# A change to a kernel

A Trainium2 kernel in Tile. Each change is traced through the code before it is run; then its result is given, and at the end why.

## The inputs

From the reference program:

~~~python
D_MODEL = 1024
BATCH = 1
SEQ = 2048
DEPTH = 1
DEC_BATCH = 8
DEC_SEQ = 16
PAST_LEN = 128
CHUNK = 64
GDN_HEADS = 4
GDN_HEAD_DIM = 128
GDN_WIDTH = GDN_HEADS * GDN_HEAD_DIM
SC_WIDTH = D_MODEL - GDN_WIDTH
GDN_CONV = 4
SC_CONV = 3
D_FF = -(-8 * D_MODEL // (3 * 256)) * 256
EPS = 1e-6
OFF_QKV = 3 * GDN_WIDTH
OFF_Z = OFF_QKV + GDN_WIDTH
OFF_B = OFF_Z + GDN_HEADS
OFF_A = OFF_B + GDN_HEADS
OFF_SB = OFF_A + SC_WIDTH
OFF_SC = OFF_SB + SC_WIDTH
IN_DIM = OFF_SC + SC_WIDTH
kernel_name = 'hybrid_gdn_shortconv_stream_step'
_drawn_inputs = setup_inputs
def setup_inputs(seed: int = 0) -> dict:
    key = jax.random.key(seed)
    ks = jax.random.split(key, 24)
    f32 = jnp.float32
    def nrm(k, shape, scale):
        return jax.random.normal(k, shape, f32) * scale
    def gain(k, shape):
        return 1.0 + 0.02 * jax.random.normal(k, shape, f32)
    dt = jnp.exp(jax.random.uniform(ks[9], (DEPTH, GDN_HEADS), f32, np.log(1e-3), np.log(1e-1)))
    return {
        'x_prompt': nrm(ks[0], (BATCH, SEQ, D_MODEL), 1.0),
        'x_sample': nrm(ks[1], (DEC_BATCH, DEC_SEQ, D_MODEL), 1.0),
        'cache_gdn_conv': nrm(ks[2], (DEPTH, DEC_BATCH, GDN_CONV - 1, 3 * GDN_WIDTH), 1.0),
        'state_gdn': nrm(ks[3], (DEPTH, DEC_BATCH, GDN_HEADS, GDN_HEAD_DIM, GDN_HEAD_DIM), 0.05),
        'cache_sc_conv': nrm(ks[4], (DEPTH, DEC_BATCH, SC_CONV - 1, SC_WIDTH), 1.0),
        'norm_mix_pre': gain(ks[5], (DEPTH, D_MODEL)),
        'w_in': nrm(ks[6], (DEPTH, D_MODEL, IN_DIM), D_MODEL ** -0.5),
        'conv_qkv_w': nrm(ks[7], (DEPTH, GDN_CONV, 3 * GDN_WIDTH), GDN_CONV ** -0.5),
        'a_log': jnp.log(jax.random.uniform(ks[8], (DEPTH, GDN_HEADS), f32, 1.0, 16.0)),
        'dt_bias': dt + jnp.log(-jnp.expm1(-dt)),
        'gdn_norm_w': gain(ks[10], (DEPTH, GDN_HEAD_DIM)),
        'conv_sc_w': nrm(ks[11], (DEPTH, SC_CONV, SC_WIDTH), SC_CONV ** -0.5),
        'w_o': nrm(ks[12], (DEPTH, D_MODEL, D_MODEL), D_MODEL ** -0.5),
        'norm_mix_post': gain(ks[13], (DEPTH, D_MODEL)),
        'norm_ffn_pre': gain(ks[14], (DEPTH, D_MODEL)),
        'w_gate': nrm(ks[15], (DEPTH, D_MODEL, D_FF), D_MODEL ** -0.5),
        'w_up': nrm(ks[16], (DEPTH, D_MODEL, D_FF), D_MODEL ** -0.5),
        'w_down': nrm(ks[17], (DEPTH, D_FF, D_MODEL), D_FF ** -0.5),
        'norm_ffn_post': gain(ks[18], (DEPTH, D_MODEL)),
    }
def setup_inputs(seed=0):
    import zlib
    import numpy as np
    out = dict(_drawn_inputs(seed))
    spreads = {}
    factors = {'gdn_norm_w': 5.744, 'norm_mix_post': 3.327, 'norm_ffn_pre': 3.429, 'norm_ffn_post': 5.037}
    for name, (base, spread) in spreads.items():
        noise = np.random.default_rng([zlib.crc32(name.encode()), seed]).standard_normal(out[name].shape)
        drawn = base * np.exp(spread * noise) if base else spread * noise
        out[name] = __import__('jax').numpy.asarray(drawn.astype(out[name].dtype))
    for name, factor in factors.items():
        out[name] = (out[name] * factor).astype(out[name].dtype)
    return out
~~~

## The kernel

This version passes the check below. Parts that the changes do not touch are left out, as marked.

~~~python
from contextlib import ExitStack
import numpy as np
import concourse.bass as bass
import concourse.tile as tile
from concourse import mybir
from concourse._compat import with_exitstack
F32 = mybir.dt.float32
F32R = mybir.dt.float32r
BF16 = mybir.dt.bfloat16
AF = mybir.ActivationFunctionType
ALU = mybir.AluOpType
PSUM = bass.MemoryType.PSUM
DRAM = bass.MemoryType.DRAM
P = 128
D = 1024
KD = D // P
H = 4
DFF = 2816
NF = DFF // P
NT = 17
SAMPLE = 16
NS = 8
LS = 16
EPS = 1e-6
NEG = -1.0e30
GROUPS = [[0, 1, 16], [2, 3, 4], [5, 6, 7], [8, 9, 10], [11, 12, 13], [14, 15]]
MAXT = max(len(g) for g in GROUPS)
W1 = MAXT * P
TLS = True
O_SPLIT = 14
NPD, NPT, NPG = 3, 2, 2
NR, NKV = 3, 3
NWB = 12
NDA = 6
NDR = 4
NWE = 2
NSP = 2
NDW = 21
FGROUPS = [list(range(0, 6)), list(range(6, 12)), list(range(12, 17))]
FPLACE = {t: (gi, i) for gi, g in enumerate(FGROUPS) for i, t in enumerate(g)}
FCHUNKS = [range(0, 4), range(4, 8), range(8, 12), range(12, 16), range(16, 22)]
FCH = {f: (ch, kk) for ch, c in enumerate(FCHUNKS) for kk, f in enumerate(c)}
CONSTS = {"ident": (0, 128), "ones": (128, 256), "tri_p": (256, 384), "tri_s": (384, 512),
          "blk_s": (512, 640), "smask": (640, 648), "neg_p": (648, 776), "neg_s": (776, 904)}
NCONST = 904
def shape_constants():
    c = np.zeros((P, NCONST), np.float32)
    i = np.arange(P)
    c[:, 0:128] = np.eye(P)
    c[:, 128:256] = 1.0
    c[:, 256:384] = i[:, None] <= i[None, :]
    same = (i[:, None] // LS) == (i[None, :] // LS)
    c[:, 384:512] = same & (i[:, None] <= i[None, :])
    c[:, 512:640] = same
    c[:, 648:776] = np.where(c[:, 256:384] > 0, 0.0, NEG)
    c[:, 776:904] = np.where(c[:, 384:512] > 0, 0.0, NEG)
    c[:, 640:648] = (i[:, None] // LS) == np.arange(NS)[None, :]
    return c
# ... lines 59 to 87 left out
):
    nc = tc.nc
    V, A, G, T = nc.vector, nc.scalar, nc.gpsimd, nc.tensor
    const = ctx.enter_context(tc.tile_pool(name="const", bufs=1))
    dram = ctx.enter_context(tc.tile_pool(name="dram", bufs=1, space=DRAM))
    mixd = [dram.tile([P, KD, P], F32, name=f"mixd{t}") for t in range(NT)]
    wsplit = [dram.tile([P, 2, KD, P], F32, name=f"wsplit{j}") for j in range(28)]
    hTd = [dram.tile([P, KD, len(g) * P], F32, name=f"hTd{gi}") for gi, g in enumerate(FGROUPS)]
    partd = [[dram.tile([len(g) // 2, P, 7, len(c) // 2, P], F32, name=f"partd{gi}_{ch}") for ch, c in enumerate(FCHUNKS)]
             for gi, g in enumerate(FGROUPS)]
    lastd = [dram.tile([P, 2, len(c) // 2, P], F32, name=f"lastd{ch}") for ch, c in enumerate(FCHUNKS)]
    fsplit = [dram.tile([P, 7, 2, 512], F32, name=f"fsplit{f}") for f in range(NF)]
    x2d = [dram.tile([P, D], F32, name=f"x2d{t}") for t in range(NT)]
    cst = const.tile([P, NCONST], F32, name="cst")
    nc.scalar.dma_start(out=cst[:, 0:256], in_=consts[:, 0:256])
    late = lambda: nc.scalar.dma_start(out=cst[:, 256:], in_=consts[:, 256:])
    ident, ones, tri_p, tri_s, blk_s, smask, neg_p, neg_s = (cst[:, a:b] for a, b in CONSTS.values())
    vec = const.tile([P, 17], F32, name="vec")
# ... lines 106 to 109 left out
    neghalf = const.tile([P, 4 * MAXT], F32, name="neghalf")
    V.memset(neghalf, -0.5)
    def rstd(small, ss, n, scale, eps, tag):
        m = small.tile([P, n], F32, tag=tag + "m", name=tag + "m")
        V.tensor_scalar(out=m, in0=ss, scalar1=scale, scalar2=eps, op0=ALU.mult, op1=ALU.add)
        r = small.tile([P, n], F32, tag=tag + "r", name=tag + "r")
        G.tensor_tensor(out=r, in0=m, in1=neghalf[:, :n], op=ALU.pow)
        return r
    def mm3(ps, pairs):
        n = len(pairs)
        for i, (l, r) in enumerate(pairs):
            T.matmul(ps, l, r, start=(i == 0), stop=(i == n - 1))
    ps_o = ExitStack()
    ps_p = ctx.enter_context(ExitStack())
    with ExitStack() as ph:
        psd = ps_p.enter_context(tc.tile_pool(name="psd", bufs=NPD, space=PSUM))
        pst = ps_p.enter_context(tc.tile_pool(name="pst", bufs=NPT, space=PSUM))
        gp = ph.enter_context(tc.tile_pool(name="gdn", bufs=1))
        wk = ph.enter_context(tc.tile_pool(name="wk", bufs=1))
        small = ph.enter_context(tc.tile_pool(name="small", bufs=2))
        def obank():
            return pso.tile([P, 512], F32, tag="o", name="obank")
        def tbank():
            return pst.tile([P, 512], F32, tag="t", name="tbank")
        def bank():
            return psg.tile([P, 512], F32, tag="g", name="gbank")
        S = gp.tile([P, H, P], F32, tag="S", name="S_init", bufs=2)
        V.memset(S, 0.0)
        junk = gp.tile([P, D // 2], BF16, name="junk")
        junkv = gp.tile([P, D // 2], BF16, name="junkv")
        junkq = gp.tile([P, P], BF16, name="junkq")
        junko = gp.tile([P, P], BF16, name="junko")
        inner = ph.enter_context(ExitStack())
        psg = inner.enter_context(tc.tile_pool(name="psg", bufs=NPG, space=PSUM))
        pso = inner.enter_context(tc.tile_pool(name="pso", bufs=8 - NPD - NPT - NPG, space=PSUM))
        dp = inner.enter_context(tc.tile_pool(name="dp", bufs=1))
        hp = inner.enter_context(tc.tile_pool(name="hp", bufs=KD + 3))
        wp = inner.enter_context(tc.tile_pool(name="wp", bufs=2))
        cp = inner.enter_context(tc.tile_pool(name="cp", bufs=2))
        def spread(r, n):
            c = n * P
            rg = small.tile([P, W1], F32, tag="rg", name="rg", bufs=1)
            V.tensor_mul(rg[:, :c].rearrange("p (t i) -> p t i", t=n), ident.unsqueeze(1).broadcast_to([P, n, P]),
                         r.unsqueeze(2).broadcast_to([P, n, P]))
            ps = tbank()
            T.matmul(ps[:, :c], ones, rg[:, :c], start=True, stop=True)
            rb = small.tile([P, W1], F32, tag="rb", name="rb", bufs=1)
            A.copy(rb[:, :c], ps[:, :c])
            return rb
        def x_prep(tiles):
            n = len(tiles)
            c = n * P
            ss = small.tile([P, MAXT], F32, tag="xss", name="xss")
            s2 = small.tile([P, MAXT], F32, tag="xs2", name="xs2")
            for i, t in enumerate(tiles):
                for q in range(2):
                    xt = cp.tile([P, D // 2], F32, tag="x", name="xt")
# ... lines 167 to 176 left out
            for k in range(KD):
                xk = cp.tile([P, W1], F32, tag="xk", name="xk", bufs=3)
# ... lines 179 to 181 left out
                h = hp.tile([P, W1], F32R, tag="hi", name="hi")
                l = hp.tile([P, W1], F32R, tag="lo", name="lo")
# ... lines 184 to 189 left out
        def x_first(tiles):
# ... lines 191 to 194 left out
            for k in range(KD):
                raw = ubuf[k] if k < len(ubuf) else gp.tile([P, H, P], F32, tag="dt", name="dt", bufs=2 * MAXT)
# ... lines 197 to 199 left out
                xk = cp.tile([P, W1], F32, tag="xk", name="xk", bufs=3)
# ... lines 201 to 212 left out
            for k in range(KD):
                raw = raws[k]
                V.tensor_mul(raw, raw, rb[:, :c])
                l = hp.tile([P, W1], F32R, tag="lo", name="lo")
                h = hp.tile([P, W1], F32R, tag="hi", name="hi")
# ... lines 218 to 223 left out
        def gate_prep(tiles, hi, lo):
# ... lines 225 to 228 left out
            mm3(ps[:16, :c], [(wba[:, k, :], v[k][:, :c]) for k in range(KD) for v in (hi, lo)])
            bsb = small.tile([16, W1], F32, tag="bsb", name="bsb", bufs=1)
            A.activation(bsb[:, :c], ps[:16, :c], AF.Identity, scale=gsct[:, 0:1], bias=gbia[:, 0:1])
            ps = tbank()
            for i in range(n):
                T.transpose(ps[:, i * 16:(i + 1) * 16], bsb[:, i * P:(i + 1) * P], ident[:16, :16])
            def sm(nm, w=4 * MAXT):
                return small.tile([P, w], F32, tag=nm, name=nm)
            m = n * 8
            yv, mx, ab, e, u, l, cr, ru, sp = (sm(nm, 8 * MAXT) for nm in
                                               ("yv", "mx", "ab", "ee", "uu", "ll", "cr", "ru", "sp"))
            ps3 = ps[:, :16 * n].rearrange("p (t c) -> p t c", c=16)
            y3 = yv[:, :m].rearrange("p (t c) -> p t c", c=8)
            V.tensor_copy(y3, ps3[:, :, 0:8])
            V.tensor_add(y3, y3, ps3[:, :, 8:16])
            V.tensor_scalar_max(mx[:, :m], yv[:, :m], 0.0)
            V.scalar_tensor_tensor(ab[:, :m], yv[:, :m], -1.0, yv[:, :m], op0=ALU.mult, op1=ALU.max)
            A.activation(e[:, :m], ab[:, :m], AF.Exp, scale=-1.0)
            V.tensor_scalar_add(u[:, :m], e[:, :m], 1.0)
# ... lines 248 to 282 left out
            rw = small.tile([4 * MAXT, P], F32, tag="rw", name="rw", bufs=1)
            V.tensor_scalar_mul(rw[:m], ps[:m, :P], -1.0)
            grow = dram.tile([4 * MAXT, P], F32, name=f"grow{tiles[0]}")
            nc.scalar.dma_start(out=grow[:m], in_=rw[:m])
            dts = []
            for i, t in enumerate(tiles):
                dt = gp.tile([P, H, P], F32, tag="dt", name="dt", bufs=2 * MAXT)
# ... lines 290 to 297 left out
        def weights(j, gi):
            w2 = wp.tile([P, 2, KD, P], F32R, tag="w2", name="w2", bufs=3)
# ... lines 300 to 304 left out
            for q in range(2):
                c = slice(4 * q, 4 * q + 4)
                wr = wp.tile([P, KD // 2, P], F32, tag="wr", name="wr", bufs=3)
# ... lines 308 to 315 left out
        def project(j, hi, lo, c):
            jj, wh, wl = pending.pop(0)
            assert jj == j
            ps = psd.tile([P, 512], F32, tag="d", name="dbank")
            pairs = []
            for k in range(KD):
                pairs += [(wh[:, k, :], hi[k][:, :c]), (wh[:, k, :], lo[k][:, :c]), (wl[:, k, :], hi[k][:, :c])]
            mm3(ps[:, :c], pairs)
            fetch()
            return ps
        order = [(j, gi) for gi in range(len(GROUPS)) for j in range(28)]
        pending = []
        def fetch():
            if order:
                j, gi = order.pop(0)
                pending.append((j, *weights(j, gi)))
        def taps(acc, raw, w, n, cols):
            for d in range(n - 1):
                V.scalar_tensor_tensor(acc, raw(d), w[:, d:d + 1], acc, op0=ALU.mult, op1=ALU.add)
        def conv_qkv(tiles, ci, ps, dst):
# ... lines 336 to 340 left out
            acc = cp.tile([P, W1], F32, tag="acc", name="acc", bufs=3)
            if npr:
                R = cp.tile([P, 3 + W1], F32, tag="R", name="R", bufs=NR)
# ... lines 344 to 348 left out
            if npr < n:
                Rs = cp.tile([P, NS, 3 + LS], F32, tag="Rs", name="Rs")
# ... lines 351 to 356 left out
        def sumsq(ps, n, nm):
            ss = small.tile([P, n], F32, tag=nm, name=nm)
            for i in range(n):
                A.activation(junkq, ps[:, i * P:(i + 1) * P], AF.Square, accum_out=ss[:, i:i + 1])
            return ss
        def qkv_stage(tiles, hi, lo, gt, pool):
            n = len(tiles)
            c = n * P
            kt = pool.tile([P, H, MAXT, P], F32, tag="kt", name="kt")
            vt = pool.tile([P, H, MAXT, P], F32, tag="vt", name="vt")
            kT, qT, ssq = [], [], []
            sb = gt["sb"].rearrange("p (t h) -> p t h", h=H)
            for h in range(H):
                raw = cp.tile([P, W1], F32, tag="kvT", name="kraw", bufs=NKV)
# ... lines 371 to 382 left out
                o = pool.tile([P, W1], F32, tag="kT", name="kT", bufs=H)
                A.copy(o[:, :c], ps[:, :c])
                kT.append(o)
            for h in range(H):
                raw = cp.tile([P, W1], F32, tag="kvT", name="vraw", bufs=NKV)
# ... lines 388 to 393 left out
            for h in range(H):
                o = pool.tile([P, W1], F32, tag="qT", name="qT", bufs=H)
# ... lines 396 to 402 left out
        def z_stage(tiles, hi, lo, gt):
            c = len(tiles) * P
            sz = gp.tile([P, H, W1], F32, tag="sz", name="sz")
            for h in range(H):
                ps = project(12 + h, hi, lo, c)
                A.activation(sz[:, h, :c], ps[:, :c], AF.Silu)
            gt["sz"] = sz
        def sc_stage(tiles, hi, lo):
# ... lines 411 to 414 left out
            for b in range(4):
                w = scw[:, b, :]
                pC = project(16 + 3 * b, hi, lo, c)
                cs = cp.tile([P, W1], F32, tag="cs", name="cs")
                A.copy(cs[:, :c], pC[:, :c])
                pH = project(17 + 3 * b, hi, lo, c)
                acc = cp.tile([P, W1], F32, tag="acc", name="acc", bufs=3)
                if npr:
                    u = cp.tile([P, 3 + W1], F32, tag="R", name="u", bufs=NR)
# ... lines 424 to 428 left out
                if npr < n:
                    us = cp.tile([P, NS, 3 + LS], F32, tag="Rs", name="us")
# ... lines 431 to 437 left out
                yo = cp.tile([P, W1], F32, tag="cs", name="yo")
# ... lines 439 to 441 left out
        def pair_stage(tiles, gi, gt):
            n = len(tiles)
            sa = dram.tile([MAXT, 4, H, 32, 32], F32, name=f"sa{gi}")
            sT = dram.tile([MAXT, 4, H, 32, 32], F32, name=f"sT{gi}")
            sU = dram.tile([MAXT, 4, H, 32, 32], F32, name=f"sU{gi}")
            gt["AU"], gt["QK"] = [], gt["dt"]
            for i in range(n):
# ... lines 449 to 454 left out
                au = gp.tile([P, H, P], F32, tag="AU", name="AU", bufs=MAXT)
# ... lines 456 to 462 left out
            As = wk.tile([P, NS * (P + LS)], F32, tag="As", name="As")[:, :1024].rearrange("p (j i) -> p j i", j=32)
            Ts = wk.tile([P, NS * (P + LS)], F32, tag="Ts", name="Ts")[:, :1024].rearrange("p (j i) -> p j i", j=32)
            nc.sync.dma_start(out=As[:m], in_=sa[:n].rearrange("t b h j i -> (t b h) j i"))
            V.memset(Ts[:m], 0.0)
            V.memset(Ts[:m].rearrange("p i j -> p (i j)")[:, 0:1024:33], 1.0)
            for j in range(31):
                pr = wk.tile([P, 256], F32, tag="pr", name="pr")
# ... lines 470 to 478 left out
        def level_stage(tiles, gt):
            gt["U"] = []
            for i, t in enumerate(tiles):
                s = t == SAMPLE
                U = ubuf[MAXT] if s else ubuf[i]
# ... lines 484 to 493 left out
                xs = wk.tile([P, H, 64], F32, tag="xs", name="xs")
# ... lines 495 to 516 left out
                xs = wk.tile([P, H, 64], F32, tag="xs", name="xs")
# ... lines 518 to 522 left out
        h4 = lambda a: a.rearrange("p (h d) -> p h d", h=H)
        def bc(a):
            return a.unsqueeze(2).broadcast_to([P, H, P])
        def out_stage(t, i, o, gt):
            sso = small.tile([P, H], F32, tag="sso", name="sso")
            for h in range(H):
                A.activation(junko, o[:, h, :], AF.Square, accum_out=sso[:, h:h + 1])
            e = small.tile([P, H], F32, tag="sqe", name="sqe")
            for h in range(H):
                V.tensor_scalar(out=e[:, h:h + 1], in0=gt["ssq"][h][:, i:i + 1], scalar1=EPS, scalar2=P * P * EPS,
                                op0=ALU.add, op1=ALU.mult)
            V.tensor_add(e, e, sso)
            f = rstd(small, e, H, 1.0 / P, 0.0, "of")
            V.tensor_mul(o, o, bc(f))
            ps = obank()
            for h in range(H):
                T.transpose(ps[:, h * P:(h + 1) * P], o[:, h, :], ident)
            ot = wk.tile([P, H, P], F32, tag="ot", name="ot")
            V.scalar_tensor_tensor(ot, h4(ps), g_hd, gt["sz"][:, :, i * P:(i + 1) * P], op0=ALU.mult, op1=ALU.mult)
            nc.scalar.dma_start(out=mixd[t][:, 0:4, :], in_=ot)
        def chunk_stage(t, i, gt, S):
# ... lines 544 to 548 left out
            r = wk.tile([P, H, P], F32, tag="r", name="r")
# ... lines 550 to 552 left out
            U = gt["U"][i]
            for h in range(H):
                T.matmul(ps[:, h * P:(h + 1) * P], U[:, h, :], r[:, h, :], start=True, stop=True)
            yt = wk.tile([P, H, P], F32, tag="yt", name="yt")
            A.copy(yt, h4(ps))
            kl = wk.tile([P, H, P], F32, tag="kl", name="kl")
# ... lines 559 to 562 left out
            Sn = gp.tile([P, H, P], F32, tag="S", name="S", bufs=2)
# ... lines 564 to 569 left out
            o = wk.tile([P, H, P], F32, tag="o", name="o")
# ... lines 571 to 577 left out
        def sample_stage(t, i, gt):
            c0, c1 = i * P, (i + 1) * P
            kz = wk.tile([P, NS * (P + LS)], F32, tag="As", name="kz").rearrange("p (s x) -> p s x", s=NS)
            qz = wk.tile([P, NS * (P + LS)], F32, tag="Ts", name="qz").rearrange("p (s x) -> p s x", s=NS)
            G.memset(kz, 0.0)
            G.memset(qz, 0.0)
            kl = wk.tile([P, H, P], F32, tag="kl", name="kls")
            G.tensor_tensor(out=kl, in0=gt["kt"][:, :, i, :], in1=bc(gt["tl"][:, 4 * i:4 * i + 4]), op=ALU.mult)
            neG = small.tile([P, H], F32, tag="neG", name="neG")
            V.tensor_scalar_mul(neG, gt["eG"][:, 4 * i:4 * i + 4], -1.0)
            r = wk.tile([P, H, P], F32, tag="r", name="rs")
            yt = wk.tile([P, H, P], F32, tag="yt", name="yts")
            o = wk.tile([P, H, P], F32, tag="o", name="os")
            for h in range(H):
                st = wk.tile([P, NS, P], F32, tag="st", name="st", bufs=2)
                tc.keep_in_program_order(nc.sync.dma_start(out=st, in_=state[:, h].rearrange("s k v -> k s v")))
                G.tensor_copy(kz[:, :, 0:LS], gt["kT"][h][:, c0:c1].rearrange("p (s l) -> p s l", s=NS))
                G.tensor_copy(qz[:, :, 0:LS], gt["qT"][h][:, c0:c1].rearrange("p (s l) -> p s l", s=NS))
                kf, qf = kz.rearrange("p s x -> p (s x)"), qz.rearrange("p s x -> p (s x)")
                psk, psq = bank(), bank()
                for s in range(NS):
                    T.matmul(psk[:, :P], kf[:, s * P:(s + 1) * P], st[:, s, :], start=(s == 0), stop=(s == NS - 1))
                for s in range(NS):
                    T.matmul(psq[:, :P], qf[:, s * P:(s + 1) * P], st[:, s, :], start=(s == 0), stop=(s == NS - 1))
                V.scalar_tensor_tensor(r[:, h, :], psk[:, :P], neG[:, h:h + 1], gt["vt"][:, h, i, :],
                                       op0=ALU.mult, op1=ALU.add)
                V.tensor_scalar_mul(o[:, h, :], psq[:, :P], gt["eG"][:, 4 * i + h:4 * i + h + 1])
                ps = bank()
                T.matmul(ps[:, :P], gt["U"][i][:, h, :], r[:, h, :], start=True, stop=True)
                A.copy(yt[:, h, :], ps[:, :P])
                ps = bank()
                T.matmul(ps[:, :P], gt["QK"][i][:, h, :], yt[:, h, :], start=True, stop=True)
                V.tensor_add(o[:, h, :], o[:, h, :], ps[:, :P])
                for q in range(2):
                    ye = wk.tile([P, 4, P], F32, tag="ye", name="ye")
                    V.tensor_mul(ye, yt[:, h, :].unsqueeze(1).broadcast_to([P, 4, P]), bc(smask[:, 4 * q:4 * q + 4]))
                    ps = bank()
                    T.matmul(ps, kl[:, h, :], ye.rearrange("p s v -> p (s v)"), start=True, stop=True)
                    sq = st[:, 4 * q:4 * q + 4, :]
                    V.tensor_mul(sq, sq, bc(gt["eLs"][:, NS * h + 4 * q:NS * h + 4 * q + 4]))
                    V.tensor_add(sq, sq, h4(ps))
                nc.scalar.dma_start(out=state_s[:, h].rearrange("s k v -> k s v"), in_=st)
            out_stage(t, i, o, gt)
        ubuf = [gp.tile([P, H, P], F32, name=f"ubuf{i}") for i in range(MAXT + 1)]
        hi, lo = x_first(GROUPS[0])
        fetch()
        late()
        cw = gp.tile([P, 12, 4], F32, name="cw")
        scw = gp.tile([P, 4, 3], F32, name="scw")
        nc.scalar.dma_start(out=cw, in_=conv_w)
        nc.scalar.dma_start(out=scw, in_=sc_w)
        cch = gp.tile([P, 12, NS, 3], F32, name="cch")
        sch = gp.tile([P, 4, NS, 2], F32, name="sch")
        nc.scalar.dma_start(out=cch, in_=cache_c)
        nc.scalar.dma_start(out=sch, in_=cache_s)
        hist = gp.tile([P, 12, 3], F32, name="hist")
        shist = gp.tile([P, 4, 2], F32, name="shist")
        G.memset(hist, 0.0)
        G.memset(shist, 0.0)
        al = gp.tile([P, 4], F32, name="al")
        nega = gp.tile([P, 4], F32, name="nega")
# ... lines 639 to 641 left out
        gsct = gp.tile([16, 1], F32, name="gsct")
        nc.scalar.dma_start(out=gsct, in_=gsc)
        gbia = gp.tile([16, 1], F32, name="gbia")
        V.memset(gbia, 0.0)
        nc.scalar.dma_start(out=gbia[4:8, :], in_=gates[1].unsqueeze(1))
        wba_r = gp.tile([P, KD, 8], F32, name="wba_r")
        nc.scalar.dma_start(out=wba_r, in_=w_ba)
        wba = gp.tile([P, KD, 16], F32R, name="wba")
        A.copy(wba[:, :, 0:8], wba_r)
        V.tensor_sub(wba[:, :, 8:16], wba_r, wba[:, :, 0:8].bitcast(F32))
        for u in ubuf:
            G.memset(u, 0.0)
        for gi, tiles in enumerate(GROUPS):
# ... lines 655 to 661 left out
            for i, t in enumerate(tiles):
                if t == SAMPLE:
                    sample_stage(t, i, gt)
                else:
                    S = chunk_stage(t, i, gt, S)
# ... lines 667 to 674 left out
        op = ps_o.enter_context(tc.tile_pool(name="op", bufs=1, reuse_waits="tile", side="right"))
        pft = ps_p.enter_context(tc.tile_pool(name="pft", bufs=3, space=PSUM, reuse_waits="tile"))
        gpost = op.tile([P, D], F32, name="gpost")
        nc.sync.dma_start(out=gpost, in_=rows_[0].partition_broadcast(P))
        ojunk = op.tile([P, 512], BF16, name="ojunk")
        woh, wol = [], []
        for k in range(KD):
            wr = op.tile([P, D], F32, tag="xo", name="wor", bufs=2)
            nc.sync.dma_start(out=wr, in_=w_o[k])
            wh = op.tile([P, D], F32R, name=f"woh{k}")
            wl = op.tile([P, D], F32R, name=f"wol{k}")
# ... lines 686 to 689 left out
        def o_tile(t):
            mr = op.tile([P, KD, P], F32, tag="mr", name="mr")
            nc.sync.dma_start(out=mr, in_=mixd[t])
            xt = op.tile([P, D], F32, tag="xo", name="xo", bufs=2)
            nc.sync.dma_start(out=xt, in_=x[t])
            pss = [psd.tile([P, 512], F32, tag="d", name="dbank"), tbank()]
            for kh in range(2):
                mh = op.tile([P, KD // 2, P], F32R, tag="mh", name="mh", bufs=3)
                ml = op.tile([P, KD // 2, P], F32R, tag="ml", name="ml", bufs=3)
# ... lines 699 to 707 left out
            ss = op.tile([P, 4], F32, tag="oss", name="oss", bufs=2)
# ... lines 709 to 721 left out
            hx = op.tile([P, D], F32, tag="hx", name="hx")
            V.tensor_scalar_mul(hx, xt, r)
            ht = op.tile([P, KD, P], F32, tag="ht", name="ht")
            for n in range(2):
                ps = pft.tile([P, 512], F32, tag="t", name="ftbank")
# ... lines 727 to 736 left out
    def fbank():
        i = nbank[0] % 8
        nbank[0] += 1
        pool, tag = (psd, "d") if i < NPD else (pst, "t") if i < NPD + NPT else (pft, "t")
        return pool.tile([P, 512], F32, tag=tag, name="fbank")
    dring, dprep, cast = {}, [], []
    def down_chunk(ch):
        c = len(FCHUNKS[ch]) // 2
        def load(q):
            r = []
            for f in (FCHUNKS[ch][2 * q], FCHUNKS[ch][2 * q + 1]):
                t = dr.tile([P, D], F32, tag="dr", name="dr", bufs=4)
                nc.sync.dma_start(out=t, in_=w_dn[f])
                r += [t[:, :512], t[:, 512:]]
            return r
        def part(i, q):
# ... lines 753 to 764 left out
            w = pool.tile([P, 2, 512], F32R, tag="dw", name="dw", bufs=b)
# ... lines 766 to 771 left out
        for lo in range(0, c, 2):
# ... lines 773 to 780 left out
    def prep_step(n):
        for _ in range(n):
            if dprep:
                try:
                    next(dprep[0])
                except StopIteration:
                    dprep.pop(0)
    dorder = range(len(FCHUNKS))
    late = ctx.enter_context(ExitStack())
    KH = KD // 2
    PARTS = ("B11", "T3", "T1", "T2", "B21", "T4", "B22")
    HW = max(len(g) for g in FGROUPS) * P // 2
    with ExitStack() as ph:
        fp = ph.enter_context(tc.tile_pool(name="fp", bufs=1, reuse_waits="tile"))
        def ffn_load(gi, fs):
            hw = len(FGROUPS[gi]) * P // 2
            for k in range(KD):
                h = fs.tile([P, 2 * HW], F32, tag="h", name="fh", bufs=KD)
                nc.sync.dma_start(out=h[:, :2 * hw], in_=hTd[gi][:, k, :])
                yield h
        def blocks(gi, hs, k):
            hw = len(FGROUPS[gi]) * P // 2
            return hs[k][:, :hw], hs[k][:, hw:2 * hw], hs[KH + k][:, :hw], hs[KH + k][:, hw:2 * hw]
        def ffn_sums(gi, hs, fs):
            hw = len(FGROUPS[gi]) * P // 2
            t3 = []
            for k in range(KH):
                b11, b12, b21, b22 = blocks(gi, hs, k)
                t3.append(fs.tile([P, HW], F32, tag="t3", name="ft3", bufs=KH)[:, :hw])
                V.tensor_sub(t3[k], b22, b12)
                V.tensor_sub(b12, b12, b11)
            return t3
        def ffn_prep(gi, hs, t3, X, names):
            hw = len(FGROUPS[gi]) * P // 2
            for nm in names:
                X[nm] = ([], [])
                for k in range(KH):
# ... lines 818 to 823 left out
                    if gi == 1 and nm == "B11":
                        h = fd.tile([P, HW], F32R, tag="xh", name="xh", bufs=KH)
                        l = fe.tile([P, 512], F32R, tag="s" + "ABCD"[k], name="xl")
                    else:
                        h = fp.tile([P, HW], F32R, tag=f"xh{nm}{k}", name="xh")
                        l = fp.tile([P, HW], F32R, tag=f"xl{nm}{k}", name="xl")
# ... lines 830 to 835 left out
        FIRST, REST = PARTS[:4], PARTS[4:]
        with tc.tile_pool(name="fs", bufs=1, reuse_waits="tile") as fs:
            hs = list(ffn_load(0, fs))
            hid = ffn_prep(0, hs, ffn_sums(0, hs, fs), {}, PARTS)
        fe = ph.enter_context(tc.tile_pool(name="fe", bufs=1, reuse_waits="tile"))
        nw, early, wl = [0], [], []
        def wpair():
            if early:
                return op.tile([P, 2, 512], F32R, tag=early.pop(0), name="fw")
            pool, b = (fe, NWE) if nw[0] % NWB < NWE else (fb, NWB - NWE)
            nw[0] += 1
            return pool.tile([P, 2, 512], F32R, tag="w", name="fw", bufs=b)
        def gu_weights(gi, f):
            rg = fe.tile([P, D], F32, tag="rg", name="rg", bufs=2)
            ru = fe.tile([P, D], F32, tag="ru", name="ru", bufs=2)
# ... lines 851 to 858 left out
            else:
                nc.sync.dma_start(out=rg, in_=w_gu[f, 0].rearrange("p k c -> p (k c)"))
                wl[:] = [nc.sync.dma_start(out=ru, in_=w_gu[f, 1].rearrange("p k c -> p (k c)"))]
                s = [fe.tile([P, 512], F32, tag=nm, name=nm) for nm in ("sA", "sB", "sC", "sD")]
# ... lines 863 to 878 left out
        def ffetch(n=7):
            if n == 7 and not forder:
                return
            if not fpend or len(fpend[-1][2]) == 7:
                gi, f = forder.pop(0)
                fpend.append((gi, f, [], gu_weights(gi, f)))
            for _ in range(n):
                fpend[-1][2].append(next(fpend[-1][3]))
        def product(ps, w, b, first):
            wh, wl = w
            bh, bl = b
            hw = ps.shape[-1]
            for k in range(KH):
                c = slice(k * P, (k + 1) * P)
                for ci, (w_, b_) in enumerate(((wh, bh), (wh, bl), (wl, bh))):
                    T.matmul(ps, w_[:, c], b_[k][:, :hw], start=(first and k == 0 and ci == 0),
                             stop=(k == KH - 1 and ci == 2), skip_group_check=not first)
        def gu_start(gi, f, X):
            hw = len(FGROUPS[gi]) * P // 2
            g_, f_, W, _ = fpend[0]
            assert (g_, f_) == (gi, f)
            banks = [fbank()[:, :hw] for _ in range(4)]
            for b, w, nm in zip(banks, W, ("B11", "T3", "T1", "T2")):
                product(b, w, X[nm], True)
            return banks
# ... lines 904 to 911 left out
        fb = ph.enter_context(tc.tile_pool(name="fb", bufs=1, reuse_waits="tile"))
        side = ExitStack()
        fd = side.enter_context(tc.tile_pool(name="fd", bufs=1, reuse_waits="tile", side="right"))
        ffetch(5 - NWE)
        def gate_up(gi, f, X, banks):
# ... lines 917 to 919 left out
            def ct(nm):
                return fb.tile([P, HW], F32, tag=nm, name=nm)[:, :hw]
# ... lines 922 to 948 left out
            if kk % 2 == 0:
                a11 = fb.tile([P, HW], F32, tag="a11", name="a11", bufs=2)
                a21 = fb.tile([P, HW], F32, tag="a21", name="a21", bufs=2)
                held[gi] = a11, a21
                v1, v2 = a11[:, :hw], a21[:, :hw]
            else:
                a11, a21 = held[gi]
                pt = fb.tile([P, 6, HW], F32, tag="pt", name="pt")
# ... lines 957 to 977 left out
        for gi in range(len(FGROUPS)):
# ... lines 979 to 983 left out
            for f in range(NF):
# ... lines 985 to 994 left out
                elif f == 10:
                    side.close()
                    dr = late.enter_context(tc.tile_pool(name="dr", bufs=1, reuse_waits="tile", side="right"))
                    c = len(FCHUNKS[0]) // 2
                    a = dr.tile([P, 2, c * P], F32, name="ar0")
                    nc.sync.dma_start(out=a, in_=partd[0][0][0, :, 0:2].rearrange("p i q c -> p i (q c)"))
                    first_parts = [dr.tile([P, 2, c * P], F32R, name=f"as0{i}") for i in range(2)]
# ... lines 1002 to 1008 left out
    with ExitStack() as ph:
        dn = ph.enter_context(tc.tile_pool(name="dn", bufs=1, reuse_waits="tile"))
        MC = max(len(c) for c in FCHUNKS)
        def acc_add(dst, ps, eng=V):
            if eng is V:
                V.tensor_add(dst, dst, ps)
            else:
                G.tensor_tensor(out=dst, in0=dst, in1=ps, op=ALU.add)
        def rows(u):
            gi, j = u
            g, hw = FGROUPS[gi][0] * P, len(FGROUPS[gi]) * P // 2
            n = P if j < len(FGROUPS[gi]) // 2 else 64
            return [(g + j * P, n), (g + hw + j * P, n)]
        yr = y.rearrange("t p d -> (t p) d")
        def load_x2(xt, p0, r0, n):
            while n:
                t, o = divmod(r0, P)
                m = min(n, P - o)
                nc.sync.dma_start(out=xt[p0:p0 + m], in_=x2d[t][o:o + m])
                p0, r0, n = p0 + m, r0 + m, n - m
        def split(v, e, first=False):
            n = v.shape[-1]
            a = dn.tile([P, 2, MC * P // 2], F32R, tag="as", name="as", bufs=NDA)
            ins = A.copy(a[:, 0, :n], v)
            if first:
                cast[:] = [ins]
            e.tensor_tensor(out=a[:, 1, :n], in0=v, in1=a[:, 0, :n].bitcast(F32), op=ALU.subtract)
            return a
        def load_parts(src, lo, hi):
            n = src.shape[-2] * P
            a = dn.tile([P, 4, MC * P // 2], F32, tag="ar", name="ar", bufs=3)
            nc.sync.dma_start(out=a[:, :hi - lo, :n], in_=src[:, lo:hi].rearrange("p i q c -> p i (q c)"))
            return [a[:, i, :n] for i in range(hi - lo)]
        def product(ps, ch, a, i, start):
            c = len(FCHUNKS[ch]) // 2
            while (ch, i, c - 1) not in dring:
                prep_step(1)
            for q in range(c):
                w = dring[ch, i, q]
                for ci, (x_, y_) in enumerate(((0, 0), (0, 1), (1, 0))):
                    T.matmul(ps, a[:, x_, q * P:(q + 1) * P], w[:, y_], start=(start and q == 0 and ci == 0),
                             stop=(q == c - 1 and ci == 2), skip_group_check=True)
        def finish(v, places):
            xt = dr.tile([P, D], F32, tag="dr", name="xr", bufs=4)
            for p0, (r0, n) in places:
                load_x2(xt, p0, r0, n)
            ss = dn.tile([P, 2], F32, tag="ss2", name="fss2", bufs=2)
# ... lines 1056 to 1065 left out
        def evac(dst, ps, ch):
            if ch == 0:
                A.copy(dst, ps)
            else:
                acc_add(dst, ps)
        def down_pair(ch, u, last):
# ... lines 1072 to 1077 left out
            if u not in acc:
                acc[u] = dn.tile([P, 4, 512], F32, name=f"acc{gi}_{j}")
# ... lines 1080 to 1097 left out
        def down_single(ch, u):
            src = lastd[ch]
            a1, a2 = load_parts(src, 0, 2)
            if u not in acc:
                acc[u] = dn.tile([P, 2, 512], F32, name="accs")
# ... lines 1103 to 1118 left out
        for ch, chunk in enumerate(FCHUNKS):
            end = ch == len(FCHUNKS) - 1
            if ch == 1:
                gpo = dn.tile([P, D], F32, name="gpo")
                nc.sync.dma_start(out=gpo, in_=rows_[1].partition_broadcast(P))
                junk = dn.tile([P, 512], BF16, name="junkd")
# ... lines 1125 to 1133 left out
def pack(i):
# ... lines 1135 to 1157 left out
    a["vecs"] = np.concatenate([f["norm_mix_pre"][0].reshape(KD, P).T, f["norm_ffn_pre"][0].reshape(KD, P).T,
                                f["gdn_norm_w"][0].reshape(1, P).T], axis=1)
    a["rows"] = np.concatenate([f["norm_mix_post"], f["norm_ffn_post"]])
    a["gates"] = np.concatenate([f["a_log"], f["dt_bias"]])
    a["gsc"] = np.array(([-1.0] * 4 + [1.0] * 4) * 2, np.float32).reshape(16, 1)
    a["consts"] = shape_constants()
    return {k: np.ascontiguousarray(v) for k, v in a.items()}
_OUTS = [("y", (NT, P, D)), ("conv_p", (P, 12, 3)), ("sc_p", (P, 4, 2)), ("state_p", (P, H, P)),
         ("conv_s", (P, 12, NS, 3)), ("sc_s", (P, 4, NS, 2)), ("state_s", (NS, H, P, P))]
def kernel(**inputs):
# ... lines 1168 to 1171 left out
    for name, a in pack(inputs).items():
        arrays[f"in_{name}"] = a
        args.append(nc.dram_tensor(f"in_{name}", a.shape, mybir.dt.from_np(a.dtype), kind="ExternalInput").ap())
    for name, shape in _OUTS:
        args.append(nc.dram_tensor(f"out_{name}", shape, F32, kind="ExternalOutput").ap())
# ... lines 1177 to 1191 left out
~~~

## The check

Each version is built for the chip and then run in the instruction-level simulator with its race detector on. The run must end, and the outputs must be finite and agree with the reference within bounds. A version can fail by a data race, a semaphore race, a deadlock, NaN or inf, wrong values, a read of memory that it has not written, or a refusal by the build. The simulator fills memory that was never written with NaN and refuses most reads of bytes that still belong to an earlier tile. Tile gives a tile its slot at its first write; tiles of one tag take their slots in the order in which the code first writes them, while other ready work may be reordered; a deadlock over slots is found when the kernel is built.

## Change 1, to the kernel above

~~~diff
--- before.py
+++ after.py
@@ -41,8 +41,9 @@
 FCHUNKS = [range(0, 4), range(4, 8), range(8, 12), range(12, 16), range(16, 22)]
 FCH = {f: (ch, kk) for ch, c in enumerate(FCHUNKS) for kk, f in enumerate(c)}
 CONSTS = {"ident": (0, 128), "ones": (128, 256), "tri_p": (256, 384), "tri_s": (384, 512),
-          "blk_s": (512, 640), "smask": (640, 648), "neg_p": (648, 776), "neg_s": (776, 904)}
-NCONST = 904
+          "blk_s": (512, 640), "smask": (640, 648), "neg_p": (648, 776), "neg_s": (776, 904),
+          "pick": (904, 912), "half": (912, 914)}
+NCONST = 914
 def shape_constants():
     c = np.zeros((P, NCONST), np.float32)
     i = np.arange(P)
@@ -54,6 +55,8 @@
     c[:, 512:640] = same
     c[:, 648:776] = np.where(c[:, 256:384] > 0, 0.0, NEG)
     c[:, 776:904] = np.where(c[:, 384:512] > 0, 0.0, NEG)
+    c[:, 904:912] = (i[:, None] % 32 < 8) & (i[:, None] % 8 == np.arange(8)[None, :])
+    c[:, 912:914] = (i[:, None] // LS) % 2 == np.arange(2)[None, :]
     c[:, 640:648] = (i[:, None] // LS) == np.arange(NS)[None, :]
     return c
 @with_exitstack
@@ -101,7 +104,7 @@
     cst = const.tile([P, NCONST], F32, name="cst")
     nc.scalar.dma_start(out=cst[:, 0:256], in_=consts[:, 0:256])
     late = lambda: nc.scalar.dma_start(out=cst[:, 256:], in_=consts[:, 256:])
-    ident, ones, tri_p, tri_s, blk_s, smask, neg_p, neg_s = (cst[:, a:b] for a, b in CONSTS.values())
+    ident, ones, tri_p, tri_s, blk_s, smask, neg_p, neg_s, pick, half = (cst[:, a:b] for a, b in CONSTS.values())
     vec = const.tile([P, 17], F32, name="vec")
     nc.scalar.dma_start(out=vec, in_=vecs)
     g_pre = vec[:, 0:8]
@@ -226,21 +229,21 @@
             npr = sum(t != SAMPLE for t in tiles)
             c = n * P
             ps = tbank()
-            mm3(ps[:16, :c], [(wba[:, k, :], v[k][:, :c]) for k in range(KD) for v in (hi, lo)])
-            bsb = small.tile([16, W1], F32, tag="bsb", name="bsb", bufs=1)
-            A.activation(bsb[:, :c], ps[:16, :c], AF.Identity, scale=gsct[:, 0:1], bias=gbia[:, 0:1])
+            for k in range(KD):
+                for q, v in enumerate((hi, lo)):
+                    r = slice(32 * (2 * (k % 2) + q), 32 * (2 * (k % 2) + q) + 32)
+                    T.matmul(ps[r, :c], wba[:, k, :], v[k][:, :c].bitcast(F32), start=(k < 2), stop=(k >= KD - 2))
+            bsb = small.tile([P, W1], F32, tag="bsb", name="bsb", bufs=1)
+            A.activation(bsb[:, :c], ps[:, :c], AF.Identity, scale=gsct[:, 0:1], bias=gbia[:, 0:1])
             ps = tbank()
             for i in range(n):
-                T.transpose(ps[:, i * 16:(i + 1) * 16], bsb[:, i * P:(i + 1) * P], ident[:16, :16])
+                T.matmul(ps[:, i * 8:(i + 1) * 8], bsb[:, i * P:(i + 1) * P], pick, start=True, stop=True)
             def sm(nm, w=4 * MAXT):
                 return small.tile([P, w], F32, tag=nm, name=nm)
             m = n * 8
             yv, mx, ab, e, u, l, cr, ru, sp = (sm(nm, 8 * MAXT) for nm in
                                                ("yv", "mx", "ab", "ee", "uu", "ll", "cr", "ru", "sp"))
-            ps3 = ps[:, :16 * n].rearrange("p (t c) -> p t c", c=16)
-            y3 = yv[:, :m].rearrange("p (t c) -> p t c", c=8)
-            V.tensor_copy(y3, ps3[:, :, 0:8])
-            V.tensor_add(y3, y3, ps3[:, :, 8:16])
+            V.tensor_copy(yv[:, :m], ps[:, :m])
             V.tensor_scalar_max(mx[:, :m], yv[:, :m], 0.0)
             V.scalar_tensor_tensor(ab[:, :m], yv[:, :m], -1.0, yv[:, :m], op0=ALU.mult, op1=ALU.max)
             A.activation(e[:, :m], ab[:, :m], AF.Exp, scale=-1.0)
@@ -460,8 +463,8 @@
                     r = slice(32 * b, 32 * b + 32)
                     nc.sync.dma_start(out=sa[i, b].rearrange("h j i -> j h i"), in_=au[r, :, r])
             m = n * 16
-            As = wk.tile([P, NS * (P + LS)], F32, tag="As", name="As")[:, :1024].rearrange("p (j i) -> p j i", j=32)
-            Ts = wk.tile([P, NS * (P + LS)], F32, tag="Ts", name="Ts")[:, :1024].rearrange("p (j i) -> p j i", j=32)
+            As = wk.tile([P, 1024], F32, tag="As", name="As").rearrange("p (j i) -> p j i", j=32)
+            Ts = wk.tile([P, 1024], F32, tag="Ts", name="Ts").rearrange("p (j i) -> p j i", j=32)
             nc.sync.dma_start(out=As[:m], in_=sa[:n].rearrange("t b h j i -> (t b h) j i"))
             V.memset(Ts[:m], 0.0)
             V.memset(Ts[:m].rearrange("p i j -> p (i j)")[:, 0:1024:33], 1.0)
@@ -577,10 +580,11 @@
             return Sn
         def sample_stage(t, i, gt):
             c0, c1 = i * P, (i + 1) * P
-            kz = wk.tile([P, NS * (P + LS)], F32, tag="As", name="kz").rearrange("p (s x) -> p s x", s=NS)
-            qz = wk.tile([P, NS * (P + LS)], F32, tag="Ts", name="qz").rearrange("p (s x) -> p s x", s=NS)
-            G.memset(kz, 0.0)
-            G.memset(qz, 0.0)
+            kf = wk.tile([P, NS * 32], F32, tag="kz", name="kz")
+            qf = wk.tile([P, NS * 32], F32, tag="qz", name="qz")
+            kz, qz = (a.rearrange("p (s x) -> p s x", s=NS) for a in (kf, qf))
+            G.memset(kf, 0.0)
+            G.memset(qf, 0.0)
             kl = wk.tile([P, H, P], F32, tag="kl", name="kls")
             G.tensor_tensor(out=kl, in0=gt["kt"][:, :, i, :], in1=bc(gt["tl"][:, 4 * i:4 * i + 4]), op=ALU.mult)
             neG = small.tile([P, H], F32, tag="neG", name="neG")
@@ -593,12 +597,12 @@
                 tc.keep_in_program_order(nc.sync.dma_start(out=st, in_=state[:, h].rearrange("s k v -> k s v")))
                 G.tensor_copy(kz[:, :, 0:LS], gt["kT"][h][:, c0:c1].rearrange("p (s l) -> p s l", s=NS))
                 G.tensor_copy(qz[:, :, 0:LS], gt["qT"][h][:, c0:c1].rearrange("p (s l) -> p s l", s=NS))
-                kf, qf = kz.rearrange("p s x -> p (s x)"), qz.rearrange("p s x -> p (s x)")
                 psk, psq = bank(), bank()
-                for s in range(NS):
-                    T.matmul(psk[:, :P], kf[:, s * P:(s + 1) * P], st[:, s, :], start=(s == 0), stop=(s == NS - 1))
-                for s in range(NS):
-                    T.matmul(psq[:, :P], qf[:, s * P:(s + 1) * P], st[:, s, :], start=(s == 0), stop=(s == NS - 1))
+                for ps, f in ((psk, kf), (psq, qf)):
+                    for e in range(2):
+                        for s in range(e, NS, 2):
+                            rows = slice(16 * (s - e), 16 * (s - e) + 32)
+                            T.matmul(ps[rows, :P], f[:, 32 * s - 16 * e:32 * s - 16 * e + 32], st[:, s, :], start=not e, stop=bool(e))
                 V.scalar_tensor_tensor(r[:, h, :], psk[:, :P], neG[:, h:h + 1], gt["vt"][:, h, i, :],
                                        op0=ALU.mult, op1=ALU.add)
                 V.tensor_scalar_mul(o[:, h, :], psq[:, :P], gt["eG"][:, 4 * i + h:4 * i + h + 1])
@@ -608,11 +612,14 @@
                 ps = bank()
                 T.matmul(ps[:, :P], gt["QK"][i][:, h, :], yt[:, h, :], start=True, stop=True)
                 V.tensor_add(o[:, h, :], o[:, h, :], ps[:, :P])
+                ye = wk.tile([P, 2, P], F32, tag="ye", name="ye")
+                V.tensor_mul(ye, yt[:, h, :].unsqueeze(1).broadcast_to([P, 2, P]), half.unsqueeze(2).broadcast_to([P, 2, P]))
                 for q in range(2):
-                    ye = wk.tile([P, 4, P], F32, tag="ye", name="ye")
-                    V.tensor_mul(ye, yt[:, h, :].unsqueeze(1).broadcast_to([P, 4, P]), bc(smask[:, 4 * q:4 * q + 4]))
                     ps = bank()
-                    T.matmul(ps, kl[:, h, :], ye.rearrange("p s v -> p (s v)"), start=True, stop=True)
+                    for g in (2 * q, 2 * q + 1):
+                        rows = slice(32 * g, 32 * g + 32)
+                        T.matmul(ps[:, 256 * (g % 2):256 * (g % 2) + 256], kl[rows, h, :], ye[rows].rearrange("p s v -> p (s v)"),
+                                 start=True, stop=True)
                     sq = st[:, 4 * q:4 * q + 4, :]
                     V.tensor_mul(sq, sq, bc(gt["eLs"][:, NS * h + 4 * q:NS * h + 4 * q + 4]))
                     V.tensor_add(sq, sq, h4(ps))
@@ -639,16 +646,16 @@
         nc.scalar.dma_start(out=al, in_=gates[0].partition_broadcast(P))
         A.activation(nega, al, AF.Exp)
         V.tensor_scalar_mul(nega, nega, -1.0)
-        gsct = gp.tile([16, 1], F32, name="gsct")
+        gsct = gp.tile([P, 1], F32, name="gsct")
         nc.scalar.dma_start(out=gsct, in_=gsc)
-        gbia = gp.tile([16, 1], F32, name="gbia")
+        gbia = gp.tile([P, 1], F32, name="gbia")
         V.memset(gbia, 0.0)
         nc.scalar.dma_start(out=gbia[4:8, :], in_=gates[1].unsqueeze(1))
         wba_r = gp.tile([P, KD, 8], F32, name="wba_r")
         nc.scalar.dma_start(out=wba_r, in_=w_ba)
-        wba = gp.tile([P, KD, 16], F32R, name="wba")
+        wba = gp.tile([P, KD, 32], F32, name="wba")
+        V.memset(wba, 0.0)
         A.copy(wba[:, :, 0:8], wba_r)
-        V.tensor_sub(wba[:, :, 8:16], wba_r, wba[:, :, 0:8].bitcast(F32))
         for u in ubuf:
             G.memset(u, 0.0)
         for gi, tiles in enumerate(GROUPS):
@@ -1159,7 +1166,7 @@
                                 f["gdn_norm_w"][0].reshape(1, P).T], axis=1)
     a["rows"] = np.concatenate([f["norm_mix_post"], f["norm_ffn_post"]])
     a["gates"] = np.concatenate([f["a_log"], f["dt_bias"]])
-    a["gsc"] = np.array(([-1.0] * 4 + [1.0] * 4) * 2, np.float32).reshape(16, 1)
+    a["gsc"] = np.array(([-1.0] * 4 + [1.0] * 4) * 16, np.float32).reshape(P, 1)
     a["consts"] = shape_constants()
     return {k: np.ascontiguousarray(v) for k, v in a.items()}
 _OUTS = [("y", (NT, P, D)), ("conv_p", (P, 12, 3)), ("sc_p", (P, 4, 2)), ("state_p", (P, H, P)),
~~~

### Trace

1. Hunks in order.
- `CONSTS`, `NCONST`: `cst` grows to 914 columns; `pick` 904:912, `half` 912:914.
- `shape_constants` fills both.
- The unpack line names `pick, half`.
- `gate_prep`: four column-tiled groups in one `tbank()` (pool `pst`, tag "t"); `bsb` goes to 128 partitions; a matmul with `pick` replaces the transpose; one copy into `yv`.
- `pair_stage`: tags "As", "Ts" shrink to 1024 columns.
- `sample_stage`: new tags "kz", "qz", 256 columns each.
- `psk`, `psq` products become 32-partition outputs.
- `ye` becomes [P, 2, P]; the state update becomes two row-sliced matmuls per `bank()` (pool `psg`, tag "g").
- `gsct`, `gbia` become [P, 1]; `wba` becomes F32 [P, KD, 32], zeroed first.
- `pack`: `gsc` has 128 rows.

2. Are the constants written before they are read? `late()` loads `cst[:, 256:]`, which includes 904:914, and is called before the group loop. `pick[p, j]` is 1 where p % 32 < 8 and p % 8 == j: for column j, partitions j, 32+j, 64+j, 96+j. `half[p, e]` is 1 where (p // 16) % 2 == e. The assignment to a [128, 8] and a [128, 2] slice matches the broadcast shapes.

3. Gate matmuls. The quadrant is 2*(k%2)+q. k=0: hi to partitions 0:32, lo to 32:64, both `start`. k=1: hi to 64:96, lo to 96:128, both `start`. k=2 to 5 accumulate in the same places. k=6 stops quadrants 0 and 1, k=7 stops 2 and 3. Does a later `start` clear an open group? The Trainium skill, page "PSUM — Partial Sum Buffer", gives the cleared region as the bank times the quadrants written, and treats groups in different quadrants as independent. Each matmul has M=32 from `wba[:, k, :]`, exactly one quadrant, so each quadrant sees one `start`. All have K=128 from partition 0, so these are column tiles of one row tile, which the same page allows in one bank. N is c = 384, or 256 for the last group, within 512.

4. Values of the gate path. `V.memset(wba, 0.0)` precedes `A.copy(wba[:, :, 0:8], wba_r)`, so rows 8..31 of each quadrant are written as zero and `ps[:, :c]` is written on all 128 partitions. `gsct` has period 8, so partitions 32q+j carry the same sign as j. `gbia[4:8]` is the only nonzero bias, so the bias is added once, in quadrant 0. The `pick` matmul gives out[token, j] = sum of `bsb` rows j, 32+j, 64+j, 96+j, the full sum over k of hi and lo. Outputs for i = 0, 1, 2 land at columns 0:8, 8:16, 16:24, each a closed single-matmul group whose data survive the next `start`. `yv[:, :m]` with m = 24 gets the (t, 8) layout that `y3` had. Both operands are F32 after `.bitcast(F32)`. The rest of `gate_prep` is left out.

5. "As" and "Ts" at 1024 columns equal the old `[:, :1024]` view, and `kz`, `qz` no longer share those tags. Per partition the pool loses 2 × 512 bytes and 1024 bytes of `ye`, and gains 2 × 1024 bytes: net zero. `wba` adds 512 bytes, `cst` 40.

6. `psk`, `psq`. `kf` holds sequence s at columns 32s..32s+15, zeros at 32s+16..32s+31 from `G.memset(kf, 0.0)`; the copies only touch `0:LS`. e=0: s=0 gives rows 0:32, columns 0:32; s=2 rows 32:64, columns 64:96; s=6 rows 96:128, columns 192:224; each with `start`. Data fall on output rows 0..15 of the quadrant. e=1: s=1 gives rows 0:32, columns 16:48, that is 16 zeros then sequence 1; s=7 gives rows 96:128, columns 208:240, inside 256. Tokens of sequence s end on partitions 16s..16s+15, as before. One `start` and one `stop` per quadrant, all 128 partitions written, K=128 throughout. The loop's `ps` is rebound by `ps = bank()` afterwards, and `rows` is local to `sample_stage`.

7. State update, values. For g, the contraction runs over tokens 32g..32g+31, sequences 2g and 2g+1. `ye[p, e, :]` keeps `yt` where the token is in half e, so column block e is sequence 2g+e. q=0: g=0 writes columns 0:256 (sequences 0, 1), g=1 columns 256:512 (2, 3). q=1: g=2 and g=3 give sequences 4 to 7. `h4(ps)` lines up with `st[:, 4q:4q+4, :]`. Both are closed groups, so the second `start` only clears bits. `ye` is written once per h and read four times; tag "ye" has one slot and is released after those reads.

8. State update, bank access. `ps = bank()` is taken once per q, outside `for g in (2 * q, 2 * q + 1)`. The operands `kl[rows, h, :]` and `ye[rows]` start at partition 32g with K=32. The Trainium skill, page "TensorE: Matmul & The Clock Gate", takes the row tile from the operands' start partition and states that matmuls in distinct row groups run concurrently, a few nanoseconds apart. So q=0 puts row tiles 0 and 32 into one bank, and q=1 row tiles 64 and 96. M is 128, so both write all four quadrants. The PSUM page bars different row tiles from one bank at the same time, makes software responsible for the ordering, and reports the collision also for wide outputs; disjoint columns 0:256 and 256:512 are the same 2 KiB bank. What separates the two? They are adjacent on TensorE. Both wait on `kl` and `ye`, produced before the first. The bank's release wait falls on the first write. No data dependency links the second to completion of the first, and two TensorE instructions under Tile get queue order only. Program order of start and end still lets them overlap. The old code issued one K=128 matmul for the whole bank. The conflict arises at h=0, q=0 of the sample tile, in group [0, 1, 16].

9. Across q, each `bank()` is a separate tile; with NPG = 2 live tiles sit in different banks, and slot reuse waits on `V.tensor_add(sq, sq, h4(ps))`. `psk` and `psq` hold both slots until their VectorE reads, as in the unchanged lines, so the next `bank()` is freed without a cycle.

10. Weighing. Values, first writes and space close in steps 2 to 7 and 9. A builder objection to interleaved groups or to tiles at partition 96 is possible, but no printed line shows one. The unordered pair of step 8 is present on every schedule, in the first group. The forecast is a PSUM bank conflict between two row-tile matmuls, reported as a data race.

Verdict before the run: it fails with a data race (chance of passing: 14 in 100).

### Result

The version failed with a data race.

~~~text
PsumBankConflict: PSUM bank conflict (core 0): PE WRITE(gbank_1809) and the earlier PE WRITE(gbank_1809) both use PSUM bank 6, partitions 0-31, and nothing orders them: the earlier instruction is PE instruction #926 and engine PE is only synchronized with PE instructions through #916. PSUM collision: two Tensor Engine matmuls from different row tiles (stationary operands at SBUF partitions 0 and 32, tiling mode 32x128) write the same PSUM bank quadrant (partitions 0-127 and 0-127) without ordering. The PE array runs different row tiles of one tiling mode concurrently; on trn2 this is NRT error 1004 (PSUM_COLLISION) at 4 or more fp32 columns per matmul and silently wrong sums at 1-2 columns.
Prior Instruction I-1810 :  PE Matmult wait:S[DVE_49]>=438 out=[dt.float32@gbank_1809_set:[[512, 128], [1, 256]]] in=[dt.float32@ye_1807_set:[[256, 32], [1, 256]], dt.float32@kls_1770_set:[[512, 32], [1, 128]]] start_tensor_calc=True stop_tensor_calc=True tile_size=(32, 128) tile_position=(0, 0) 
Current Instruction I-1811 :  PE Matmult out=[dt.float32@gbank_1809_set+256:[[512, 128], [1, 256]]] in=[dt.float32@ye_1807_set+8192:[[256, 32], [1, 256]], dt.float32@kls_1770_set+16384:[[512, 32], [1, 128]]] start_tensor_calc=True stop_tensor_calc=True tile_size=(32, 128) tile_position=(32, 0)  update:S[PE_49]+=8
~~~

## Trying a fix

Step 8 found it: I-1810 (row tile 0) and I-1811 (row tile 32) are the g=0 and g=1 matmuls, both writing `gbank_1809` in bank 6 under one `ps = bank()`. Each row tile needs its own bank. The other new matmuls keep K=128.

~~~diff
--- before.py
+++ after.py
@@ -616,12 +616,12 @@
                 V.tensor_mul(ye, yt[:, h, :].unsqueeze(1).broadcast_to([P, 2, P]), half.unsqueeze(2).broadcast_to([P, 2, P]))
                 for q in range(2):
-                    ps = bank()
+                    sq = st[:, 4 * q:4 * q + 4, :]
+                    V.tensor_mul(sq, sq, bc(gt["eLs"][:, NS * h + 4 * q:NS * h + 4 * q + 4]))
                     for g in (2 * q, 2 * q + 1):
                         rows = slice(32 * g, 32 * g + 32)
-                        T.matmul(ps[:, 256 * (g % 2):256 * (g % 2) + 256], kl[rows, h, :], ye[rows].rearrange("p s v -> p (s v)"),
-                                 start=True, stop=True)
-                    sq = st[:, 4 * q:4 * q + 4, :]
-                    V.tensor_mul(sq, sq, bc(gt["eLs"][:, NS * h + 4 * q:NS * h + 4 * q + 4]))
-                    V.tensor_add(sq, sq, h4(ps))
+                        ps = bank()
+                        T.matmul(ps[:, :256], kl[rows, h, :], ye[rows].rearrange("p s v -> p (s v)"), start=True, stop=True)
+                        sg = st[:, 2 * g:2 * g + 2, :]
+                        V.tensor_add(sg, sg, ps[:, :256].rearrange("p (s v) -> p s v", s=2))
                 nc.scalar.dma_start(out=state_s[:, h].rearrange("s k v -> k s v"), in_=st)
             out_stage(t, i, o, gt)
~~~

Adjacent row tiles now write separate live tiles, and with `NPG` = 2 the matmul of g=2 waits for the `V.tensor_add` that read g=0's bank, which follows that matmul's completion. Each add reads 256 written columns for sequences 2g and 2g+1, after the decay multiply. No pool grows. The new risk is the denser turnover of two slots, but each is freed without needing a later one. A fault hidden in later code remains possible; passing is likely. Chance of passing: 86 in 100.

The patched version passed the check.

The run confirms that giving adjacent row tiles separate "g" tiles cures the fault and that two slots suffice; the patched version was not run on a chip. "Each row tile needs its own bank" is too strong: one bank can serve several row tiles if each waits for the one before, and here four share two slots. Given up are the one bank and the one 512-column add per q. No other place needs mending.

## Why change 1 failed

The deciding rule is in the Trainium skill, page "PSUM — Partial Sum Buffer": different row tiles may not access one bank at the same time, and software must order them; disjoint columns do not help. A chip would be harmed: that page reports error 1004 from 4 fp32 columns per matmul, and these write 256. Before the change, one K=128 matmul filled each bank, so no second row tile existed to collide with it.

The trace in hindsight. Step 8 decided it and holds. The message bears out "h=0": `kls` is read at offsets 0 and 16384 = 32 × 512, and a later head would add 128 × h to both; q=0 follows from the tile positions. The trace named no second fault, and none appeared. Step 10's doubts about interleaved groups and partition 96 are settled for the build and simulator: the build accepted them, and the patched version keeps the column-tiled gate and `psk`/`psq` matmuls and uses `rows` 96:128. On a chip: not run. Step 4 left the unprinted rest of `gate_prep` unjudged.

To carry over. When one K=128 matmul is split into matmuls whose operands start at different partitions (0, 32, 64, 96), check where the PSUM tile is allocated relative to the loop: two row tiles of one tiling mode writing the same quadrants of one bank with nothing ordering them collide even on disjoint columns.
